# A change to a kernel

A Trainium2 kernel in Tile. Each change is traced through the code before it is run; then its result is given, and at the end why.

## The inputs

From the reference program:

~~~python
D_MODEL = 1024
BATCH = 1
SEQ = 512
DEPTH = 1
PLE_DIM = 256
D_RG = D_MODEL // 2
RG_BLOCKS = 8
RG_BLOCK = D_RG // RG_BLOCKS
CONV_WIDTH = 4
RG_C = 8.0
D_HG = D_MODEL // 2
HG_HEAD_DIM = 128
HG_HEADS = D_HG // HG_HEAD_DIM
HG_CHUNK = 64
D_MIX = D_RG + D_HG
D_IN = 2 * D_RG + 4 * D_HG
EPS = 1e-6
DEPTH_2 = 4
CTX_LEN = 256
GRID_W = 64
N_MIXERS = 3
N_CONV_LAYERS = (DEPTH_2 + 2) // N_MIXERS
N_RWKV_LAYERS = (DEPTH_2 + 1) // N_MIXERS
N_ATTN_LAYERS = DEPTH_2 // N_MIXERS
CONV_WIDTH_2 = 31
RWKV_HEAD = 64
RWKV_HEADS = D_MODEL // RWKV_HEAD
DECAY_LORA = 64
ICLR_LORA = 64
ATTN_HEAD = 128
ATTN_Q_HEADS = D_MODEL // 64
ATTN_KV_HEADS = ATTN_Q_HEADS // 2
ATTN_GROUP = ATTN_Q_HEADS // ATTN_KV_HEADS
ATTN_QW = ATTN_Q_HEADS * ATTN_HEAD
ATTN_KVW = ATTN_KV_HEADS * ATTN_HEAD
Q_BLOCK = 128
ROPE_THETA = 10000.0
AXIS_DIM = ATTN_HEAD // 2
NORM_EPS = 1e-6
LN_EPS = 1e-5
GN_EPS = 64e-5
_drawn_inputs = setup_inputs
def setup_inputs(seed=0):
    out = dict(first_inputs(seed))
    for name, value in second_inputs(seed + 1).items():
        if name != "x":
            out[name + "_2"] = value
    return out
def setup_inputs(seed=0):
    import zlib
    import numpy as np
    out = dict(_drawn_inputs(seed))
    spreads = {}
    factors = {'conv_b': 2.735,
     'rg_ba': 8.0,
     'rg_bx': 6.442,
     'hg_lb': 8.0,
     'ple_norm_w': 2.824,
     'b_ple_gate': 2.79,
     'norm_g_2': 2.88,
     'conv_db_2': 4.808,
     'conv_ln_g_2': 5.447,
     'conv_ln_b_2': 6.332,
     'rwkv_w1_2': 8.0,
     'rwkv_w2_2': 8.0,
     'rwkv_a0_2': 3.354,
     'rwkv_a1_2': 2.955,
     'rwkv_a2_2': 2.873,
     'rwkv_ln_g_2': 8.0,
     'rwkv_ln_b_2': 8.0,
     'attn_q_g_2': 8.0,
     'attn_k_g_2': 8.0,
     'final_g_2': 2.864}
    for name, (base, spread) in spreads.items():
        noise = np.random.default_rng([zlib.crc32(name.encode()), seed]).standard_normal(out[name].shape)
        drawn = base * np.exp(spread * noise) if base else spread * noise
        out[name] = jnp.asarray(drawn.astype(out[name].dtype))
    for name, factor in factors.items():
        out[name] = (out[name] * factor).astype(out[name].dtype)
    return out
~~~

## The kernel

This version passes the check below. Parts that the changes do not touch are left out, as marked.

~~~python
import math
from contextlib import ExitStack
import numpy as np
import concourse.bass as bass
import concourse.tile as tile
from concourse import mybir
from concourse._compat import with_exitstack
F32 = mybir.dt.float32
F32R = mybir.dt.float32r
AF = mybir.ActivationFunctionType
ALU = mybir.AluOpType
AX = mybir.AxisListType
PSUM = bass.MemoryType.PSUM
DRAM = bass.MemoryType.DRAM
P = 128
D = 1024
T = 512
TC = 256
TA = T + TC
KT = D // P
# ... lines 21 to 34 left out
CB=4
# ... lines 36 to 41 left out
PEK=((2,4,6,7),(3,6,7))
# ... lines 43 to 58 left out
class K:
# ... lines 60 to 68 left out
    def pool(self, es, name, bufs=1, **kw):
        return es.enter_context(self.tc.tile_pool(name=name, bufs=bufs, **kw))
# ... lines 71 to 88 left out
    def open_w(self, bufs=WB, **kw):
# ... lines 90 to 111 left out
    def _load_cols(self, pool, g0, g1):
        nc = self.nc
        for g in range(g0, g1):
            r0, r1 = g * P, min(NCOL, (g + 1) * P)
            rows = pool.tile([P, P], F32, name="rows")
            for name, cnt in VECS:
# ... lines 118 to 120 left out
                src = self.ins[name]
                nd = len(src.shape)
                if nd > 1:
                    src = src.rearrange(" ".join("abcd"[:nd]) + " -> (" + " ".join("abcd"[:nd]) + ")")
                src = src.rearrange("(r p) -> r p", p=P)
# ... lines 126 to 153 left out
    def linear_fm(self, ps, w, c0, xh, xl, spans, kts=KT):
        self.matmul_fm(ps, self.wblock(w, 0, kts, c0, P), xh, xl, spans, kts)
    def matmul_fm(self, ps, wb, xh, xl, spans, kts=KT):
# ... lines 157 to 164 left out
    def linear_tm(self, w, c0, xh, xl, tiles, done, kts=KT, last=1):
        nc = self.nc
        pss = [self.mm() for _ in tiles]
# ... lines 168 to 197 left out
    def normed_T(self, X, gain, pool):
# ... lines 199 to 201 left out
        with self.tc.tile_pool(name="ntw", bufs=1) as work:
# ... lines 203 to 223 left out
    def first_block(self, X):
        nc, ins = self.nc, self.ins
        with ExitStack() as es:
            big = self.pool(es, "fb")
            mix = big.tile([P, KT, T], F32, name="mix")
            with ExitStack() as es2:
# ... lines 230 to 232 left out
                st = self.pool(es2, "fbs", bufs=12)
# ... lines 234 to 236 left out
                def a4(name, shape=(P, 2, T)):
                    return st.tile(list(shape), F32, name=name, tag="a4")
# ... lines 239 to 331 left out
                sc = [work.tile([P, 2, P], F32, name=f"sc{i}") for i in range(2)]
# ... lines 333 to 440 left out
        with ExitStack() as es2:
            st = self.pool(es2, "ple")
# ... lines 443 to 453 left out
            pp = st.tile([P, 4, D], F32, name="pp")
# ... lines 455 to 474 left out
    def silu_c(self):
        nc = self.nc
        self.mods, self.mraw, self.mods_read, self.mods_done, self.mods_out, self.mods_to = {}, [], 0, 0, 0, 0
        self.sc = self.const.tile([P, KT, 32], F32, name="sc")
# ... lines 479 to 481 left out
        for s, nm in enumerate(("c_2", "c_ctx_2")):
# ... lines 483 to 498 left out
        ps = self.ptr.tile([P, 512], F32, name="tr")
# ... lines 500 to 507 left out
        ps = self.ptr.tile([P, 512], F32, name="tr")
# ... lines 509 to 549 left out
    def mod_norm_T(self, segs, gs, sh, out):
        nc = self.nc
        with self.tc.tile_pool(name="mnw", bufs=1) as work:
# ... lines 553 to 568 left out
    def hT_split(self, segs, gs, sh, pool):
# ... lines 570 to 573 left out
        with self.tc.tile_pool(name="hsw", bufs=2) as work:
# ... lines 575 to 589 left out
    def conv_layer(self, i, X, XC):
# ... lines 591 to 604 left out
        with ExitStack() as es:
            es2 = es.enter_context(ExitStack())
            hp = self.pool(es2, "cvh", side="right")
            hh, hl = self.hT_split(segs, gs, sh, hp)
# ... lines 609 to 624 left out
            shift = yp.tile([P, W], F32, name="shift")
# ... lines 626 to 638 left out
            with es2:
# ... lines 640 to 649 left out
                def gated(kt):
                    pb, pa = proj(1, kt), proj(0, kt)
# ... lines 652 to 681 left out
                def conv_dve(kt, yp_):
# ... lines 683 to 687 left out
                    if kt == 0:
# ... lines 689 to 691 left out
                        for q in range(ns):
                            nc.scalar.activation(shift[:, offs[q]:offs[q] + lens[q]], ps[q][:, :lens[q]], AF.Copy, scale=float(KT))
                    nc.vector.tensor_tensor(acc, acc, shift, ALU.subtract)
                def sums_of(kt):
                    for q in range(ns):
                        rhs, sl = [], slice(offs[q], offs[q] + lens[q])
# ... lines 698 to 706 left out
                on_pe, ops = PEK[ns - 1], {}
                for kt in range(KT):
                    yp_ = gated(kt)
                    if kt in on_pe:
                        ops[kt] = spread(kt, yp_)
# ... lines 712 to 715 left out
                    if kt - 1 in on_pe:
                        conv_pe(kt - 1, *ops[kt - 1])
# ... lines 718 to 720 left out
                conv_pe(KT - 1, *ops[KT - 1])
                sums_of(KT - 2)
                gate(KT - 1)
            with ExitStack() as es2:
# ... lines 725 to 735 left out
                stat = [[self.mm(), self.mm()] for _ in range(ns)]
                for q in range(ns):
                    sv = ssb[:, offs[q]:offs[q] + lens[q]]
                    nc.scalar.activation(sv, sums[q][:, :lens[q]], AF.Copy)
# ... lines 740 to 743 left out
                def norm(k, a, b, eng):
# ... lines 745 to 750 left out
                    nc.scalar.activation(hi[:, k, a:b], y, AF.Copy)
# ... lines 752 to 757 left out
                for a, b, s1, s2 in chunks:
                    nc.scalar.activation(mean[:, a:b], s1, AF.Copy)
# ... lines 760 to 769 left out
                for nh in range(2):
                    nsl = slice(nh * 512, (nh + 1) * 512)
# ... lines 772 to 776 left out
    def final(self, X, out):
        nc = self.nc
        with ExitStack() as es:
            st = self.pool(es, "fin", bufs=2)
            fw = self.bcast_row("fg", self.ins["final_g_2"], st)
            rstd = self.rms_rstd(X, 4, st)
# ... lines 783 to 786 left out
    def rwkv_layer(self, X, XC):
        nc, ins, tc = self.nc, self.ins, self.tc
        NP, H = 8, 16
# ... lines 790 to 793 left out
        k_d, rn_d = dram("k_d", (NP, P, TA)), dram("rn_d", (H, TA))
        r_d = dram("r_d", (NP, P, TA))
        f_d, ar_d = [[dram(f"{n}{d}_d", (12, P, NP, 2, 64)) for d in range(2)] for n in ("f", "ar")]
        pc_d = dram("pc_d", (2, P, NP, 12))
        vc_d, bv_d, g_d = [dram(n, (TA, D)) for n in ("vc_d", "bv_d", "g_d")]
        o_d = [dram(f"o{d}_d", (TA, D)) for d in range(2)]
        WH = 770
        spans = [(0, 256), (258, 770)]
        lens = [256, 512]
        dst = [(0, 256), (256, 768)]
        hs = [slice(0, 64), slice(64, 128)]
# ... lines 805 to 825 left out
        selr = fp.tile([P, KT * H], F32R, name="selr")
        nc.vector.tensor_copy(selr, kca[:, KC["sel"]:KC["sel"] + KT * H])
        sel = lambda p: selr[:, H * p:H * (p + 1)]
# ... lines 829 to 843 left out
        bon = lp.tile([P, 6, H], F32, name="bon")
        pcs = lp.tile([P, 2, NP, 12], F32, name="pcs")
# ... lines 846 to 857 left out
        def lerped(n, first=False):
            his, los = [], []
            for k in range(KT):
# ... lines 861 to 863 left out
                his.append(lerp.tile([P, WH], F32R, name="lhi"))
                los.append(lerp.tile([P, WH], F32R, name="llo"))
                lerp_k(n, k, his[k], los[k])
            return (lambda k: his[k]), (lambda k: los[k])
        def low_rank():
            for nm, n, outs in (("rwkv_w1_2", 1, t1), ("rwkv_a1_2", 4, a1)):
                raw = self.raw_w()
                rv = raw[:, :KT * P].rearrange("p (k c) -> p k c", k=KT)
                for d in range(2):
                    nc.sync.dma_start(rv[:, :, d * 64:(d + 1) * 64], ins[nm][0, d].rearrange("(k p) c -> p k c", p=P))
                wh, wl = self.split_w(raw[:, :KT * P], KT * P)
                wh, wl = [t[:, :KT * P].rearrange("p (k c) -> p k c", k=KT) for t in (wh, wl)]
                ps = [self.mm() for _ in spans]
                for k in range(KT):
                    hi, lo = [feat(nm2, i, (P, WH)).bitcast(F32R) for nm2, i in (("F", 5), ("AR", 6))]
# ... lines 879 to 887 left out
                for q, (a, b) in enumerate(dst):
                    nc.scalar.activation(t[:, a:b], ps[q][:, :lens[q]], AF.Tanh if n == 1 else AF.Copy)
                hi = feat("F", 5, (P, WH))[:, :TA].bitcast(F32R)
                nc.gpsimd.tensor_scalar(hi, t, 1.0, 1.0, ALU.mult, ALU.mult)
                for d in range(2):
                    nc.scalar.activation(outs[d][hs[0]], hi[hs[d]].bitcast(F32), AF.Copy)
                    nc.vector.tensor_tensor(outs[d][hs[1]], t[hs[d]], hi[hs[d]].bitcast(F32), ALU.subtract)
                yield
        def proj_fm(nm, n, done, first=False, between=None):
            xh, xl = lerped(n, first)
            for m in range(KT):
                ps = [self.mm() for _ in spans]
                self.linear_fm([ps[q][:, :lens[q]] for q in range(2)], ins[nm][0], m * P, xh, xl, spans)
                t = stg.tile([P, TA], F32, name="so", bufs=2)
                for q, (a, b) in enumerate(dst):
                    nc.scalar.activation(t[:, a:b], ps[q][:, :lens[q]], AF.Copy)
# ... lines 904 to 908 left out
        nps = [self.ptr.tile([P, 512], F32, name="tr") for _ in range(2)]
        def done_k(p, t):
            DQ(nc, 0).dma_start(k_d[p], t)
            sq = stg.tile([P, WH], F32, name="l32", bufs=LT)[:, :TA]
            hi, lo = [feat(nm, i, (P, WH))[:, :TA].bitcast(F32R) for nm, i in (("F", 5), ("AR", 6))]
            nc.scalar.activation(sq, t, AF.Square, scale=self.col("rwkv_k_k_2", p))
            self.split_x(hi, lo, sq)
            for q, (a, b) in enumerate(dst):
                nc.tensor.matmul(nps[q][:H, :lens[q]], sel(p), hi[:, a:b], start=p == 0, stop=False)
                nc.tensor.matmul(nps[q][:H, :lens[q]], sel(p), lo[:, a:b], start=False, stop=p == NP - 1)
        proj_fm("rwkv_w_k_2", 2, done_k, True, low_rank())
        rn = stg.tile([P, TA], F32, name="so", bufs=2)[:H]
        for q, (a, b) in enumerate(dst):
            nc.scalar.activation(rn[:, a:b], nps[q][:H, :lens[q]], AF.Sqrt, bias=self.eps12[:H])
# ... lines 923 to 926 left out
        def part1(p, q, lw):
            u = Ctx()
            u.p, u.q, u.n, u.qs = p, q, 2 * p + q, slice(q * 384, (q + 1) * 384)
            u.r, u.k, u.kkh = feat("r", 0), feat("k", 1), feat("kkh", 2)
            nc.sync.dma_start(u.k, k_d[p][:, u.qs])
            for hh in range(2):
                nc.sync.dma_start(u.kkh[hs[hh]], rn_d[2 * p + hh, u.qs].partition_broadcast(64))
            nc.sync.dma_start(u.r, r_d[p][:, u.qs])
            u.tz, u.ta = [], []
            for i, x, bias, name, outs in ((0, t1, w0h, "tz", u.tz), (1, a1, a0h, "ta", u.ta)):
                pss = [self.ptr.tile([P, 512], F32, name="tr")[:, :384] for _ in range(2)]
                wh, wl = lw[i]
                for d in range(2):
                    nc.tensor.matmul(pss[d], wh[:, d, :], x[d][:, u.qs], start=True, stop=False)
                    nc.tensor.matmul(pss[d], wl[:, d, :], x[d][hs[0], u.qs], start=False, stop=True)
                    t = feat(name, 7 + i)
                    nc.scalar.activation(t, pss[d], AF.Tanh, scale=0.5, bias=bias[:, 8 * d + p:8 * d + p + 1])
                    outs.append(t)
            return u
        def part2(u):
# ... lines 947 to 949 left out
            for d in range(2):
# ... lines 951 to 959 left out
                nc.gpsimd.tensor_scalar(pcs[:, d, p, 6 * q:6 * q + 6].unsqueeze(2), Ed[:, :, en:en + 1], 1.0, 1.0,
                                        ALU.mult, ALU.mult)
                F, AR = [feat(nm, i, (P, WH))[:, :TA].rearrange("p (c f t) -> p c f t", f=2, t=64)
                         for nm, i in (("F", 5), ("AR", 6))]
                nc.vector.scalar_tensor_tensor(od(AR[:, :, 0, :]), Eex, -2.0, c3(u.kkh), ALU.mult, ALU.mult)
                nc.gpsimd.tensor_tensor(AR[:, :, 1, :], Ein, c3(u.r), ALU.mult)
# ... lines 966 to 969 left out
                u.kds.append(kd)
                nc.gpsimd.tensor_tensor(F[:, :, 1 - d, :], c3(kd), c3(tz), ALU.mult)
                nc.vector.scalar_tensor_tensor(ta, ta, 1.0, u.kkh, ALU.add, ALU.mult)
                nc.vector.tensor_tensor(od(F[:, :, d, :]), c3(ta), c3(tz), ALU.mult)
                for t, dst_ in ((F, f_d[d]), (AR, ar_d[d])):
# ... lines 975 to 985 left out
        def features(p):
            lw = []
            for src in (w2, a2):
# ... lines 989 to 991 left out
                for hh in range(2):
                    nc.sync.dma_start(w32[hs[hh]], src[:, :, p * P:(p + 1) * P])
                nc.gpsimd.tensor_scalar(wh, w32, 1.0, 1.0, ALU.mult, ALU.mult)
                nc.vector.tensor_tensor(wl, w32[hs[0]], wh[hs[0]].bitcast(F32), ALU.subtract)
                lw.append((wh, wl))
            for q in range(2):
                units.append(part1(p, q, lw))
# ... lines 999 to 1009 left out
        nc.sync.dma_start(pc_d.rearrange("d q n c -> q d n c"), pcs)
# ... lines 1011 to 1013 left out
        def group_norm(t, O, O1, bv, g, lng=None, eng=None):
            rows = slice(t * P, (t + 1) * P)
            n = 1 if eng is None else 2
            cs = [slice(i * D // n, (i + 1) * D // n) for i in range(n)]
            h3 = lambda t: t.rearrange("p (h v) -> p h v", v=64)
            for tl, src in ((O, o_d[0]), (O1, o_d[1]), (bv, bv_d), (g, g_d)):
                nc.sync.dma_start(tl, src[rows, :])
# ... lines 1021 to 1026 left out
            rs = self.small.tile([P, H], F32, name="gnr")
            for i, c in enumerate(cs):
                nc.vector.tensor_reduce(rs[:, i * H // n:(i + 1) * H // n], h3(O1[:, c]), axis=AX.X, op=ALU.add)
# ... lines 1030 to 1034 left out
            for i, c in enumerate(cs):
                r = rs[:, i * H // n:(i + 1) * H // n].unsqueeze(2).to_broadcast([P, H // n, 64])
                (eng or nc.vector).tensor_tensor(h3(O[:, c]), h3(O[:, c]), r, ALU.mult)
            for x, f in ((lng, ALU.mult), (bv, ALU.add)):
                for c in cs:
                    (eng or nc.vector).tensor_tensor(O[:, c], O[:, c], x[:, c], f)
            yield
            for c in cs:
                nc.gpsimd.tensor_tensor(O[:, c], O[:, c], g[:, c], ALU.mult)
        es = ExitStack()
        esf.close()
        b0, B = self.pool(es, "rwb0"), Ctx()
        kcb = b0.tile([P, self.NK - self.KA], F32, name="kcb")
        nc.sync.dma_start(kcb, ins["kconst"][:, self.KA:self.NK])
        kv = lambda nm, n: kcb[:, KC[nm] - self.KA:KC[nm] - self.KA + n]
        mask = kv("mask", 256).rearrange("p (d t) -> p d t", d=2)
        hb, hq = [[kv(nm, 2)[:, i:i + 1] for i in range(2)] for nm in ("hb", "hq")]
        order = [list(range(12)), [3, 2, 1, 0] + list(range(11, 3, -1))]
# ... lines 1053 to 1094 stand in the diff
            s.BK = [(B.pb if j % 2 else B.b1).tile([P, NP, P], F32, name=f"BK{d}{j % 2}") for d in range(2)]
# ... lines 1096 to 1113 stand in the diff
            for u in range(4):
                nc.tensor.transpose(ps[:, u * P:(u + 1) * P], s.F[d][:, 4 * g + u].rearrange("p f t -> p (f t)"), self.ident)
            nc.scalar.activation(s.BK[d][:, 4 * g:4 * g + 4, :], ps.rearrange("p (u t) -> p u t", u=4), AF.Copy)
        def blocks(j):
            s = st[j]
            Nt = b0.tile([P, 16, 2, 16], F32, name="Nt", tag="Xr", bufs=2)
            nc.vector.transpose(fl(Nt), fl(s.Df))
            s.Nb = b0.tile([P, 16, 16], F32, name="Nb")
            nc.vector.tensor_scalar(s.Nb, Nt[:, :, 1, :], hq[1], None, ALU.mult)
            nc.vector.scalar_tensor_tensor(s.Nb, Nt[:, :, 0, :], hq[0], s.Nb, ALU.mult, ALU.add)
        def rows(j, t0, t1):
            for t in range(t0, t1):
                tmp = b0.tile([P, 15, 15], F32, name="tmp")
                tv = tmp[:, :t, :t]
                nc.vector.tensor_tensor(tv, Xs[:, :t, :t].rearrange("p s r -> p r s"),
                                        st[j].Nb[:, t, :t].unsqueeze(1).to_broadcast([P, t, t]), ALU.mult)
                nc.vector.tensor_reduce(Xs[:, t, :t], tv, axis=AX.X, op=ALU.add)
        def back(j):
            s = st[j]
            s.Xq = []
            for tr in range(2):
                Xr = b0.tile([P, 16, 2, 16], F32, name="Xr", bufs=2)
# ... lines 1136 to 1138 left out
                Xq = b0.tile([P, 16, 2, 16], F32, name="Xq", bufs=2)
                nc.vector.transpose(fl(Xq), fl(Xr))
                s.Xq.append(Xq.rearrange("p t a u -> p u a t"))
        def expand(j):
            s = st[j]
            s.T = B.b1.tile([P, H, 64], F32, name="T")
            s.CX = B.b1.tile([P, H, 64], F32, name="CX", bufs=2)
            for o, x, b, eng in ((s.T, 1, 0, EXP[0]), (s.T, 1, 1, EXP[1]), (s.CX, 0, 0, EXP[2]), (s.CX, 0, 1, EXP[3])):
# ... lines 1147 to 1151 left out
        def first(j, g):
            s = st[j]
            ps = bank("pp")
            for u in range(8 * g, 8 * g + 8):
                for d in range(2):
                    nc.tensor.matmul(f64(ps)[hs[d], u % 8, :], s.SK[d][hs[d], u, 0:64], s.T[hs[d], u, :], start=True, stop=True)
            nc.scalar.activation(B.M[:, 8 * g:8 * g + 8, :], f64(ps), AF.Copy)
        def horner(j, it, g):
            s = st[j]
            ps = bank("pp")
            m, o = 48 - 16 * it, 16 + 16 * it
            for u in range(8 * g, 8 * g + 8):
                for d in range(2):
                    nc.tensor.matmul(f64(ps)[64 * d:64 * d + m, u % 8, o:], B.M[hs[d], u, 0:m], s.CX[hs[d], u, o:],
                                     start=True, stop=True)
            for d in range(2):
                rows = slice(64 * d, 64 * d + m)
                cx, v = s.CX[rows, 8 * g:8 * g + 8, o:], f64(ps)[rows, :, o:]
                if it == 0:
# ... lines 1171 to 1231 stand in the diff
                yield from group_norm(t, *buf, eng=nc.gpsimd)
                yield
                nc.sync.dma_start(y_d[t * P:(t + 1) * P, :], buf[0])
        normed = early_norm()
        def aside(j, i):
            for _ in range(NAS[i][j]):
                next(normed, None)
        def step(j):
            ch, p2, p1 = j >= 0, 0 < j + 1 < 12, j + 2 < 12
            sc = (lambda d, g: scores(j + 2, d, g)) if p1 else (lambda d, g: None)
            if p1:
                prep0(j + 2)
# ... lines 1244 to 1272 stand in the diff
            if p1:
                blocks(j + 2)
            for i in range(4):
                if p2:
                    horner(j + 1, 1 + i // 2, i % 2)
# ... lines 1278 to 1303 stand in the diff
            for d in range(2):
                for g in range(2):
                    tokens(0, d, g)
            back(0)
            expand(0)
            for g in range(2):
                first(0, g)
            for it in range(3):
                for g in range(2):
                    horner(0, it, g)
        vt = [0, 128, 258, 386, 514, 642]
        xh, xl = lerped(5)
        for nh in range(2):
            def done_g(j, t, ps, nh=nh):
# ... lines 1318 to 1322 left out
            if nh == T3:
# ... lines 1324 to 1327 left out
                B.b1 = self.pool(es, "rwb1")
                bp = self.pool(esl, "rwbp", side="right")
                B.M = B.b1.tile([P, H, 64], F32, name="M")
                ahead()
        vhi, vlo = [[lerp.tile([P, WH], F32R, name=n) for _ in range(KT)] for n in ("lhi", "llo")]
# ... lines 1333 to 1335 left out
        for nh in range(2):
# ... lines 1337 to 1339 left out
            def done_v(j, t, ps, nh=nh, lnb=lnb):
                cols = slice(nh * 512, (nh + 1) * 512)
                v = stg.tile([P, TA], F32, name="so", bufs=2)[:, :512]
                nc.scalar.activation(v, ps, AF.Copy)
                p3 = v.rearrange("p (h v) -> p h v", v=64)
                bc = lambda t: t.unsqueeze(2).to_broadcast([P, 8, 64])
                m = self.small.tile([P, 8], F32, name="vm")
                nc.vector.tensor_reduce(m, p3, axis=AX.X, op=ALU.add)
                nc.vector.tensor_scalar(m, m, 1.0 / 64.0, None, ALU.mult)
                vc = stg.tile([P, WH], F32, name="l32", bufs=LT)[:, :512].rearrange("p (h v) -> p h v", v=64)
                nc.vector.tensor_tensor(vc, p3, bc(m), ALU.subtract)
                DQ(nc, 3).dma_start(vc_d[j * P:(j + 1) * P, cols], vc.rearrange("p h v -> p (h v)"))
                nc.vector.tensor_tensor(p3, p3, bc(bon[:, j, 8 * nh:8 * nh + 8]), ALU.mult)
                nc.gpsimd.tensor_tensor(v, v, lnb, ALU.add)
                DQ(nc, 3).dma_start(bv_d[j * P:(j + 1) * P, cols], v)
            self.linear_tm(ins["rwkv_w_v_2"][0], nh * 512, xh, xl, vt, done_v)
        esl.close()
        self.close_w()
# ... lines 1358 to 1374 stand in the diff
                pass
        for j in range(MS, 12):
            step(j)
        lng = b0.tile([P, D], F32, name="lng", tag="SK00")
        nc.sync.dma_start(lng, ins["rwkv_ln_g_2"].rearrange("o n -> (o n)").partition_broadcast(P))
        for t in early[2:]:
            buf = [B.pb.tile([P, D], F32, name="rx", tag=tag) for tag in ("ro0", "ro1", "rbv", "rg")]
            for _ in group_norm(t, *buf, lng):
                pass
            nc.sync.dma_start(y_d[t * P:(t + 1) * P, :], buf[0])
        es.close()
        self.open_w(4)
        X, XC = self.open_stream(side="right"), self.open_ctx(side="right")
        with ExitStack() as es:
# ... lines 1389 to 1394 left out
            for t in early + late:
                rows = slice(t * P, (t + 1) * P)
                O = work.tile([P, D], F32, name="ro0", bufs=CB+1)
                if t in early:
                    nc.sync.dma_start(O, y_d[rows, :])
                else:
                    for _ in group_norm(t, O, *[work.tile([P, D], F32, name=n, bufs=CB) for n in ("ro1", "rbv", "rg")], lng):
                        pass
                for q in range(2):
# ... lines 1404 to 1406 left out
                    p3 = ps.rearrange("p (k t) -> p k t", k=4)
                    hv = hi[:, 4 * q:4 * q + 4, rows]
                    nc.scalar.activation(hv, p3, AF.Copy)
                    nc.vector.tensor_tensor(lo[:, 4 * q:4 * q + 4, rows], p3, hv.bitcast(F32), ALU.subtract)
# ... lines 1411 to 1414 left out
            for nh in range(2):
                nsl = slice(nh * 512, (nh + 1) * 512)
# ... lines 1417 to 1425 left out
    def attn_layer(self, X, XC):
# ... lines 1427 to 1433 left out
        with ExitStack() as esl:
# ... lines 1435 to 1437 left out
            hh, hl = self.hT_split([(XC, 2, 1), (X, 4, 0)], gs, sh, hp)
            self.close_stream()
            kvp = self.pool(esl, "atkv", side="right")
            kT = [kvp.tile([P, TA], F32, name="kT", bufs=8) for _ in range(8)]
            V = [kvp.tile([P, 6, HD], F32, name="V", bufs=8) for _ in range(8)]
# ... lines 1443 to 1445 left out
            hds = [Ctx() for _ in range(16)]
# ... lines 1447 to 1476 left out
            xh, xl = (lambda k: hh[:, k, :]), (lambda k: hl[:, k, :])
            with es_h:
# ... lines 1479 to 1482 left out
                for i, nm in enumerate(("attn_q_g_2", "attn_k_g_2")):
                    g = wk.tile([P, HD], F32, name=f"ag{i}", bufs=1)
                    nc.sync.dma_start(g, ins[nm].rearrange("o n -> (o n)").partition_broadcast(P))
                    c = wk.tile([P, 4, HD], F32, name=f"rc{i}", bufs=1)
                    s = wk.tile([P, 4, HD], F32, name=f"rs{i}", bufs=1)
                    nc.vector.tensor_tensor(c, rope[:, 0], g.unsqueeze(1).to_broadcast([P, 4, HD]), ALU.mult)
                    v5 = lambda t: t.rearrange("p t (a h d) -> p t a h d", a=2, h=2)
                    gv = g.rearrange("p (a h d) -> p a h d", a=2, h=2)
                    for hf in range(2):
                        nc.vector.tensor_tensor(v5(s)[:, :, :, hf, :], v5(rope[:, 1])[:, :, :, hf, :],
                                                gv[:, :, 1 - hf, :].unsqueeze(1).to_broadcast([P, 4, 2, 32]), ALU.mult)
                    tabs.append((c, s, g))
# ... lines 1495 to 1500 left out
                def rotate(ps, tab, t):
                    c, s, _ = tab
                    o = wk.tile([P, 4, HD], F32, name="rot")
                    u = wk.tile([P, 4, HD], F32, name="rot2")
                    p3 = ps.rearrange("p (h d) -> p h d", h=4)
                    nc.vector.tensor_tensor(o, p3, c[:, t, :].unsqueeze(1).to_broadcast([P, 4, HD]), ALU.mult)
                    v5 = lambda x: x.rearrange("p h (a z d) -> p h a z d", a=2, z=2)
                    sv = s[:, t, :].rearrange("p (a z d) -> p a z d", a=2, z=2)
                    for hf in range(2):
                        nc.vector.tensor_tensor(v5(u)[:, :, :, hf, :], v5(p3)[:, :, :, 1 - hf, :],
                                                sv[:, :, hf, :].unsqueeze(1).to_broadcast([P, 4, 2, 32]), ALU.mult)
# ... lines 1512 to 1519 left out
                for nh in range(2):
                    def done_k(j, t, ps, nh=nh):
                        rk = self.small.tile([P, 4], F32, name="rk")
                        stats(ps, rk)
                        rb = rk.unsqueeze(2).to_broadcast([P, 4, HD])
                        if j < 2:
                            o = wk.tile([P, 4, HD], F32, name="rot")
                            nc.vector.tensor_tensor(o, ps.rearrange("p (h d) -> p h d", h=4),
                                                    tabs[1][2].unsqueeze(1).to_broadcast([P, 4, HD]), ALU.mult)
# ... lines 1529 to 1532 left out
                        for h in range(4):
                            nc.scalar.activation(kT[4 * nh + h][:, t:t + P], pt[:, h * P:(h + 1) * P], AF.Copy)
                    self.linear_tm(w_in, QW + nh * 512, xh, xl, tiles, done_k)
                for nh in range(2):
                    def done_v(j, t, ps, nh=nh):
                        for h in range(4):
                            nc.scalar.activation(V[4 * nh + h][:, j, :], ps[:, h * HD:(h + 1) * HD], AF.Copy)
                    self.linear_tm(w_in, QW + KW + nh * 512, xh, xl, tiles, done_v)
                for g4 in range(4):
                    def done_q(j, t, ps, g4=g4):
# ... lines 1543 to 1545 left out
                        nc.scalar.activation(qs, transposed(o).rearrange("p (h t) -> p h t", h=4), AF.Copy)
# ... lines 1547 to 1561 left out
            with ExitStack() as es:
# ... lines 1563 to 1577 left out
                def softmax(hd, t):
                    u = hds[hd]
                    ps = psc.tile([P, 2, 512], F32, name="sc")
                    ts_ = slice(t * P, (t + 1) * P)
                    for z in range(2):
                        zs = slice(z * 384, (z + 1) * 384)
# ... lines 1584 to 1590 left out
                    sc = rq[:, t, hd:hd + 1]
                    nc.vector.tensor_scalar(nb, mx, sc, -1.0, ALU.mult, ALU.mult)
                    pr = ab.tile([P, TA], F32, name="pr", bufs=8)
                    sm = self.small.tile([P, 1], F32, name="sm")
                    nc.scalar.activation(pr.rearrange("p (z k) -> p z k", z=2), ps[:, :, :384], AF.Exp, scale=sc, bias=nb,
# ... lines 1596 to 1598 left out
                    u.prob.append(pr)
                def probs(hd, kt):
# ... lines 1601 to 1605 left out
                    nc.scalar.activation(u.th, pt, AF.Copy)
                    nc.vector.tensor_tensor(u.tl, pt, u.th.bitcast(F32), ALU.subtract)
                def values(hd, kt, th, tl):
# ... lines 1609 to 1614 left out
                    if kt == 5:
# ... lines 1616 to 1621 left out
                        for a, n, hi, lo in parts(hd):
                            nc.scalar.activation(hi, g4[:, a:a + n], AF.Copy)
# ... lines 1624 to 1642 left out
            X = self.open_stream()
            for t in range(4):
                nc.sync.dma_start(X[:, t, :], xd[:, t, :])
            with ExitStack() as es:
# ... lines 1647 to 1649 left out
                for nh in range(2):
                    nsl = slice(nh * 512, (nh + 1) * 512)
# ... lines 1652 to 1655 left out
def make_consts():
# ... lines 1657 to 1661 left out
    def add(name, a):
# ... lines 1663 to 1666 left out
        parts.append(a)
# ... lines 1668 to 1673 left out
    S, TT = s[:, None], t[None, :]
    same = (S // 16) == (TT // 16)
    m = np.zeros((P, 2, 2, 64))
    for d in range(2):
        isb = (h == d)[:, None]
        if d == 0:
            m[:, d, 0] = (S < TT) & ~(same & isb)
            m[:, d, 1] = S <= TT
        else:
            m[:, d, 0] = np.where(isb, (S < TT) & ~same, S > 63 - TT)
            m[:, d, 1] = np.where(isb, 63 - S >= TT, S >= TT)
    add("mask", m)
# ... lines 1686 to 1690 left out
def make_rope():
    rows = np.repeat(np.arange(T // 64), 64).astype(np.float32)
# ... lines 1693 to 1695 left out
    for a, pos in enumerate((rows, cols)):
        ang = (pos[:, None] * inv).astype(np.float32).astype(np.float64)
        for z in range(2):
            sl = slice(64 * a + 32 * z, 64 * a + 32 * z + 32)
# ... lines 1700 to 1706 left out
def build(tc, ins, out, taps=None, stages="F0123", test=None):
    k = K(tc, ins, taps)
    nc = tc.nc
    with k.es:
        k.setup()
        sd = dict(side="right") if stages[0] == "2" else {}
        X = k.open_stream(**sd)
# ... lines 1714 to 1719 left out
        if "F" not in stages:
# ... lines 1721 to 1725 left out
        XC = k.open_ctx(**sd)
        nc.sync.dma_start(XC, ins["ctx_2"].rearrange("o (t p) n -> p (o t) n", p=P))
        if "F" not in stages:
            k.mods_done = k.mods_read = k.mods_out = 24 * min(int(c) for c in stages + "3" if c != "F")
        if "0" in stages:
            if "F" not in stages:
# ... lines 1732 to 1734 left out
        if "1" in stages:
            X, XC = k.rwkv_layer(X, XC)
        if "2" in stages:
            X = k.attn_layer(X, XC)
# ... lines 1739 to 1770 left out
~~~

## The check

Each version is built for the chip and then run in the instruction-level simulator with its race detector on. The run must end, and the outputs must be finite and agree with the reference within bounds. A version can fail by a data race, a semaphore race, a deadlock, NaN or inf, wrong values, a read of memory that it has not written, or a refusal by the build. The simulator fills memory that was never written with NaN and refuses most reads of bytes that still belong to an earlier tile. Tile gives a tile its slot at its first write; tiles of one tag take their slots in the order in which the code first writes them, while other ready work may be reordered; a deadlock over slots is found when the kernel is built. The race detector takes semaphore waits and drains, with what follows from them, as order. Queue order serves between TensorE's matmuls and transposes, except in the row-tile case below; on another engine it does not order a compute instruction's write after an earlier compute instruction's read, whatever the distance. It also counts as data races, when nothing orders them, two engines on one PSUM bank and 32-partition quadrant, reads included; two matmuls from different row tiles of one tiling mode into one bank and quadrant; and two Pool instructions in which different Q7 cores both read or both write the same 16 partitions, the cores being counted from each operand's start partition. A wait on an engine's compute instruction covers its earlier compute instructions. Most reads of SBUF or PSUM bytes last written under another tensor's name are refused, padding included.

## Change 1, to the kernel above

~~~diff
--- before.py
+++ after.py
@@ -1053,42 +1053,24 @@
         def bank(pool):
             return B.__dict__[pool].tile([P, 512], F32, name="ps") if pool in B.__dict__ else self.ptr.tile([P, 512], F32, name="tr")
         f64 = lambda ps: ps.rearrange("p (u v) -> p u v", v=64)
-        ARz = [[], []]
-        def zeroed(pool, i):
-            for d in range(2):
-                t = pool.tile([P, NP, 2, P], F32, name=f"AR{d}{i}")
-                for hh in range(2):
-                    (nc.vector, nc.gpsimd)[d].memset(t[hs[hh], :, 1 - hh, :], 0.0)
-                ARz[d].append(t)
         fl = lambda t: t.rearrange("p t a u -> p (t a u)")
         st = [Ctx() for _ in range(12)]
         def load(j):
             s = st[j]
             s.c = [order[d][j] for d in range(2)]
-            s.F = []
+            s.F, s.AR = [], []
             for d in range(2):
-                F = (B.pb if j % 2 else b0).tile([P, NP, 2, 64], F32, name=f"F{d}{j % 2}")
-                nc.sync.dma_start(F, f_d[d][s.c[d]])
-                s.F.append(F)
-            s.AR = [ARz[d][j % 2] for d in range(2)]
-            for d in range(2):
-                for hh in range(2):
-                    nc.sync.dma_start(s.AR[d][hs[hh], :, hh, :], ar_d[d][s.c[d], hs[hh]].rearrange("p n a t -> p n (a t)"))
+                for nm, n, src, lst in (("F", 2, f_d, s.F), ("AR", 4, ar_d, s.AR)):
+                    t = (B.pb if j % n else b0).tile([P, NP, 2, 64], F32, name=f"{nm}{d}{j % n}")
+                    nc.sync.dma_start(t, src[d][s.c[d]])
+                    lst.append(t)
         def load_v(j):
             s = st[j]
             s.UV = []
             for d in range(2):
-                UV = B.pb.tile([P, H, 64], F32, name=f"UV{d}")
-                load_half(j, d, UV)
+                UV = B.pb.tile([P, H, 64], F32, name=f"UV{d}", bufs=2)
+                nc.sync.dma_start(UV[hs[1 - d]].rearrange("p u v -> p (u v)"), vc_d[s.c[d] * 64:(s.c[d] + 1) * 64, :])
                 s.UV.append(UV)
-        def load_half(j, d, t):
-            nc.sync.dma_start(t[hs[1 - d]].rearrange("p u v -> p (u v)"), vc_d[st[j].c[d] * 64:(st[j].c[d] + 1) * 64, :])
-        def state(j):
-            st[j].VS = [B.pb.tile([P, H, 64], F32, name=f"VS{d}", bufs=2) for d in range(2)]
-            for d in range(2):
-                load_half(j, d, st[j].VS[d])
-                if j == 0:
-                    nc.gpsimd.memset(st[j].VS[d][hs[d]], 0.0)
         def prep0(j):
             s = st[j]
             s.SK = [(B.pb if j % 3 else b0).tile([P, H, P], F32, name=f"SK{d}{j % 3}") for d in range(2)]
@@ -1096,18 +1078,19 @@
             s.Df = b0.tile([P, 16, 2, 16], F32, name="Df")
         def scores(j, d, g):
             s = st[j]
-            ps = bank("pp")
-            for u in range(2):
-                p = 2 * g + u
-                nc.tensor.matmul(ps[:, u * 256:(u + 1) * 256], s.F[d][:, p].rearrange("p f t -> p (f t)"),
-                                 s.AR[d][:, p].rearrange("p h t -> p (h t)"), start=True, stop=True)
-            p3 = ps.rearrange("p (u t) -> p u t", u=4)
-            gsl = slice(4 * g, 4 * g + 4)
-            for b in range(2):
-                rows = slice(64 * d + 32 * b, 64 * d + 32 * b + 32)
-                nc.scalar.activation(s.Df[rows, :, :, gsl].rearrange("p t a u -> p u a t"),
-                                     p3[rows, :, 32 * b:32 * b + 32].rearrange("p u (a t) -> p u a t", a=2), AF.Copy)
-            nc.vector.tensor_tensor(s.SK[d][:, gsl, :], p3, mask[:, d, :].unsqueeze(1).to_broadcast([P, 4, P]), ALU.mult)
+            pss = [bank("pp") for _ in range(2)]
+            for u in range(4):
+                for hh in range(2):
+                    nc.tensor.matmul(pss[hh][:, u * P:(u + 1) * P], s.F[d][hs[hh], 4 * g + u].rearrange("p f t -> p (f t)"),
+                                     s.AR[d][hs[hh], 4 * g + u].rearrange("p a t -> p (a t)"), start=True, stop=True)
+            for hh in range(2):
+                p3 = pss[hh].rearrange("p (u t) -> p u t", u=4)
+                gsl = slice(8 * g + hh, 8 * g + 8, 2)
+                for b in range(2):
+                    rows = slice(64 * d + 32 * b, 64 * d + 32 * b + 32)
+                    nc.scalar.activation(s.Df[rows, :, :, gsl].rearrange("p t a u -> p u a t"),
+                                         p3[rows, :, 32 * b:32 * b + 32].rearrange("p u (a t) -> p u a t", a=2), AF.Copy)
+                nc.vector.tensor_tensor(s.SK[d][:, gsl, :], p3, mask[:, d, :].unsqueeze(1).to_broadcast([P, 4, P]), ALU.mult)
         def tokens(j, d, g):
             s = st[j]
             ps = bank("pp")
@@ -1171,61 +1154,72 @@
                     nc.vector.tensor_tensor(cx, v, cx, ALU.add)
                 else:
                     nc.scalar.activation(cx, v, AF.Copy)
-        def shift(j):
+        def clear(ps):
+            nc.tensor.matmul(ps, zer[:, 0:P], zer, start=True, stop=False)
+        def chain_v(j):
             s = st[j]
-            s.R = B.pb.tile([P, H, 64], F32, name="Rd", bufs=2)
-            for d in range(2):
-                for hh in range(2):
-                    nc.gpsimd.tensor_scalar(s.SK[d][hs[d], hh::2, 0:64], s.AR[d][hs[hh], :, hh, 0:64], 1.0, 1.0, ALU.mult, ALU.mult)
-                    nc.gpsimd.tensor_scalar(s.R[hs[d], hh::2, :], s.AR[d][hs[hh], :, hh, 64:128], 1.0, 1.0, ALU.mult, ALU.mult)
-        def chain_g(j, g):
+            s.g = [bank("pch") for _ in range(2)]
+            for hh in range(2):
+                if j:
+                    clear(s.g[hh])
+                for p in range(NP):
+                    for d in range(2):
+                        nc.tensor.matmul(f64(s.g[hh])[hs[d], p, :], s.SK[d][hs[1 - d], 2 * p + hh, 0:64],
+                                         s.UV[d][hs[1 - d], 2 * p + hh, :], start=j == 0, stop=j == 0)
+        def chain_g(j):
+            s = st[j]
+            if j:
+                for p in range(NP):
+                    for hh in range(2):
+                        for d in range(2):
+                            nc.tensor.matmul(f64(s.g[hh])[hs[d], p, :], s.AR[d][hs[hh], p, 0, :], S[j % 2][hs[hh], d, p, :],
+                                             start=False, stop=p == NP - 1)
+            G = [B.pb.tile([P, NP, 64], F32, name="G", bufs=2) for _ in range(2)]
+            for hh in range(2):
+                nc.scalar.activation(G[hh], f64(s.g[hh]), AF.Copy)
+            return G
+        def chain_u(j, hh, G):
             s = st[j]
             ps = bank("pch")
-            for u in range(8 * g, 8 * g + 8):
+            for p in range(NP):
                 for d in range(2):
-                    nc.tensor.matmul(f64(ps)[hs[d], u % 8, :], s.SK[d][:, u, 0:64], s.VS[d][:, u, :], start=True, stop=True)
-            G = B.pb.tile([P, 8, 64], F32, name="G", bufs=2)
-            nc.scalar.activation(G, f64(ps), AF.Copy)
-            return G
-        def chain_u(j, g, G):
+                    nc.tensor.matmul(f64(ps)[hs[d], p, :], s.CX[hs[d], 2 * p + hh, :], G[hs[d], p, :], start=True, stop=True)
+            dst = [s.UV[d][hs[d], hh::2, :] for d in range(2)]
+            nc.scalar.activation(dst[0], f64(ps)[hs[0]], AF.Copy)
+            nc.vector.tensor_copy(dst[1], f64(ps)[hs[1]])
+        def chain_s(j, d):
             s = st[j]
             ps = bank("pch")
-            for u in range(8 * g, 8 * g + 8):
-                for d in range(2):
-                    nc.tensor.matmul(f64(ps)[hs[d], u % 8, :], s.CX[hs[d], u, :], G[hs[d], u % 8, :], start=True, stop=True)
-            dst = [s.UV[d][hs[d], 8 * g:8 * g + 8, :] for d in range(2)]
-            nc.scalar.activation(dst[0], f64(ps)[hs[0]], AF.Copy)
-            nc.vector.tensor_copy(dst[1], f64(ps)[hs[1]])
-        def chain_s(j, g):
+            for p in range(NP):
+                for hh in range(2):
+                    nc.tensor.matmul(f64(ps)[hs[hh], p, :], s.BK[d][:, p, hs[hh]], s.UV[d][:, 2 * p + hh, :], start=True, stop=True)
+            o, pcb = S[(j + 1) % 2][:, d], B.pc[:, d, :, s.c[d]].unsqueeze(2).to_broadcast([P, NP, 64])
+            if j:
+                nc.vector.tensor_tensor(o, f64(ps), S[j % 2][:, d], ALU.add)
+            nc.vector.tensor_tensor(o, o if j else f64(ps), pcb, ALU.mult)
+        def chain_o(j, part):
             s = st[j]
-            ps = bank("pch")
-            for u in range(8 * g, 8 * g + 8):
-                for d in range(2):
-                    nc.tensor.matmul(f64(ps)[hs[d], u % 8, :], s.BK[d][:, u // 2, hs[u % 2]], s.UV[d][:, u, :], start=True, stop=True)
+            if part == 0:
+                s.Os = B.pb.tile([P, H, 64], F32, name="Os")
+                s.ops = [bank("pch") for _ in range(2)]
+            if part < 2:
+                if j:
+                    clear(s.ops[part])
+                for p in range(NP):
+                    for d in range(2):
+                        nc.tensor.matmul(f64(s.ops[part])[hs[d], p, :], s.SK[d][:, 2 * p + part, 64:128], s.UV[d][:, 2 * p + part, :],
+                                         start=j == 0, stop=j == 0)
+                return
+            if j:
+                for p in range(NP):
+                    for hh in range(2):
+                        for d in range(2):
+                            nc.tensor.matmul(f64(s.ops[hh])[hs[d], p, :], s.AR[d][hs[hh], p, 1, :], S[j % 2][hs[hh], d, p, :],
+                                             start=False, stop=p == NP - 1)
+            for hh in range(2):
+                nc.scalar.activation(s.Os[:, hh::2, :], f64(s.ops[hh]), AF.Copy)
             for d in range(2):
-                o = st[j + 1].VS[d][hs[d], 8 * g:8 * g + 8, :]
-                pcb = B.pc[hs[d], :, 4 * g:4 * g + 4, s.c[d]].rearrange("p h n -> p n h").unsqueeze(3).to_broadcast([64, 4, 2, 64])
-                nc.vector.tensor_tensor(o, f64(ps)[hs[d]], s.VS[d][hs[d], 8 * g:8 * g + 8, :], ALU.add)
-                o = o.rearrange("p (n h) v -> p n h v", h=2)
-                nc.vector.tensor_tensor(o, o, pcb, ALU.mult)
-        def chain_o(j, g, part):
-            s = st[j]
-            if g == 0 and part == 0:
-                s.Os = B.pb.tile([P, H, 64], F32, name="Os")
-            if part == 0:
-                s.ops = bank("pch")
-            for u in range(8 * g + 4 * part, 8 * g + 4 * part + 4):
-                o = [f64(s.ops)[hs[d], u % 8, :] for d in range(2)]
-                for d in range(2):
-                    nc.tensor.matmul(o[d], s.SK[d][:, u, 64:128], s.UV[d][:, u, :], start=True, stop=j == 0)
-                if j:
-                    for d in range(2):
-                        nc.tensor.matmul(o[d], s.R[hs[d], u, :], s.VS[d][hs[d], u, :], start=False, stop=True)
-            if part:
-                nc.scalar.activation(s.Os[:, 8 * g:8 * g + 8, :], f64(s.ops), AF.Copy)
-                if g:
-                    for d in range(2):
-                        nc.sync.dma_start(o_d[d][s.c[d] * 64:(s.c[d] + 1) * 64, :], s.Os[hs[d]].rearrange("p u v -> p (u v)"))
+                nc.sync.dma_start(o_d[d][s.c[d] * 64:(s.c[d] + 1) * 64, :], s.Os[hs[d]].rearrange("p u v -> p (u v)"))
         def early_norm():
             for t in early[:2]:
                 buf = [B.pb.tile([P, D], F32, name=n) for n in ("ro0", "ro1", "rbv", "rg")]
@@ -1244,29 +1238,25 @@
             if p2:
                 expand(j + 1)
             if ch:
-                G = [chain_g(j, g) for g in range(2)]
+                G = chain_g(j)
             sc(0, 0)
             if ch:
-                chain_u(j, 0, G[0])
+                for hh in range(2):
+                    chain_u(j, hh, G[hh])
             sc(0, 1)
-            if ch:
-                chain_u(j, 1, G[1])
-            sc(0, 2)
-            sc(0, 3)
             if ch and j < 11:
-                chain_s(j, 0)
-            if ch and j < 11:
-                chain_s(j, 1)
+                load_v(j + 1)
+                for d in range(2):
+                    chain_s(j, d)
             for g in range(4):
                 if p2:
                     if g < 2:
                         first(j + 1, g)
                     else:
                         horner(j + 1, 0, g - 2)
-                sc(1, g)
+                if g % 2 == 0:
+                    sc(1, g // 2)
                 if g == 1:
-                    if p2:
-                        shift(j + 1)
                     if j + 3 < 12:
                         load(j + 3)
                     aside(j, 0)
@@ -1278,26 +1268,23 @@
                 if p1:
                     rows(j + 2, max(1, 4 * i), 4 * i + 4)
                     tokens(j + 2, i // 2, i % 2)
-                if ch:
-                    chain_o(j, i // 2, i % 2)
+                if ch and i < 3:
+                    chain_o(j, i)
                 if i == 2:
                     aside(j, 1)
             if p1:
                 back(j + 2)
-            if 0 <= j < 11:
-                load_v(j + 1)
-                if j < 10:
-                    state(j + 2)
+            if j < 11:
+                chain_v(j + 1)
             aside(j, 2)
         Xs = b0.tile([P, 16, 16], F32, name="Xs")
         nc.vector.memset(Xs, 0.0)
         nc.vector.memset(Xs.rearrange("p t r -> p (t r)")[:, 0:256:17], 1.0)
         def ahead():
-            zeroed(b0, 0)
             load(0)
             prep0(0)
             for d in range(2):
-                for g in range(4):
+                for g in range(2):
                     scores(0, d, g)
             blocks(0)
             rows(0, 1, 16)
@@ -1358,17 +1345,14 @@
         B.pb = self.pool(es, "rwb")
         B.pp = self.pool(es, "rwpp", bufs=4, space=PSUM)
         B.pch = self.pool(es, "rwch", bufs=4, space=PSUM)
-        zeroed(B.pb, 1)
         load(1)
         B.pc = B.pb.tile([P, 2, NP, 12], F32, name="pc")
-        for d in range(2):
-            for hh in range(2):
-                nc.sync.dma_start(B.pc[hs[d], hh], pc_d[d, hs[hh]])
+        nc.sync.dma_start(B.pc, pc_d.rearrange("d q n c -> q d n c"))
+        S = [B.pb.tile([P, 2, NP, 64], F32, name=f"S{i}") for i in range(2)]
+        zer = B.pb.tile([P, 512], mybir.dt.bfloat16, name="zer")
+        nc.gpsimd.memset(zer, 0.0)
         load_v(0)
-        state(0)
-        state(1)
         with tc.manual_schedule():
-            shift(0)
             for j in range(-1, MS):
                 step(j)
             for _ in normed:
~~~

### Trace

1. Hunks, in order.
- H1: `zeroed`, `ARz`, `load_half`, `state` go. `load` fills a plain `AR` tile [P,8,2,64], tag `AR{d}{j%4}`; `UV{d}` gets bufs=2.
- H2: `scores` takes two `pp` banks and issues K=64 matmuls on `hs[hh]`; g runs 0..1.
- H3: `shift` goes. New `clear`, `chain_v`; `chain_g/u/s/o` rewritten on `pch` (4 banks), with `S[0..1]`, `zer`, `B.pc`.
- H4, H5: `step` reordered; `load_v(j+1)` precedes `chain_s`; `chain_v(j+1)` ends the step.
- H6: `ahead` runs g over 2.
- H7: `B.pc` in one DMA; `S` and bf16 `zer` allocated; `zer` memset on GpSimd.

2. `scores`. Do row tiles share a bank? hh=0 reads partitions 0–63, hh=1 reads 64–127, so these are two row tiles; the output is `pss[hh]`, one bank each. lhsT [64,128], rhs [64,128], output [128,128] at columns u*128, four filling 512. Every matmul is start/stop, nothing accumulates. `gsl` for g=1, hh=1 is 9,11,13,15, head 2p+hh for p=4..7. All 16 heads of `SK` and `Df` are written. Before the `pp` pool exists, `bank` draws from `ptr`; the passing `nps` holds two live `tr` tiles, so two slots exist.

3. AR slots. `load(j+3)` is issued in step j under tag (j+3)%4. Its previous holder is AR(j−1), last read in `chain_o(j-1, 2)` in step j−1. AR(j), read later in step j, has tag j%4 and is not displaced. Space per partition: AR falls from 4×8 KiB to 8×4 KiB (equal); VS (16 KiB) and Rd (8 KiB) go; UV +8, S +8, zer +1. No growth.

4. `pch` slots, 4. End of step −1: `s.g` takes 2. Step 0: `chain_g` copies both out; `chain_u` takes 2 and copies out; `chain_s` 2, read by VectorE at once; `s.ops` 2, released in part 2; `chain_v(1)` 2. Each tile's readers precede the allocation four later, so no cycle. `G` has bufs=2 with both live until `chain_u`, enough.

5. Writers before first reads. `S[1]` is written by `chain_s(0,d)`: `o if j else f64(ps)` reads PSUM only at j=0; `S[0]` by `chain_s(1)` from `S[1]`. `chain_g` and `chain_o` read S only `if j`. j=11 reads `S[1]`, written by `chain_s(10)`. `UV[hs[1-d]]` comes from `load_v`, `UV[hs[d]]` from `chain_u` for both hh before `chain_s`. `chain_v` reads only the loaded half. With `shift` gone, `SK[d][hs[d],:,0:64]` is not read by the chain. `zer` is memset before `clear`. `B.pc[:, d, :, c]` has partitions (hh, key), matching S rows. No unwritten read.

6. Accumulation bits. `clear` is `matmul(ps, zer[:, 0:P], zer, start=True, stop=False)`: bf16 K=128, M=128, N=512, one bank. It writes zeros to all quadrants and columns and sets all bits. The Trainium skill, PSUM — Partial Sum Buffer, states that a matmul without first_mm adds where the bit is set. For j≥1 each region [hs[d], p] gets V term then S term, both start=False, giving the sum. For j=0 each region gets one start=True matmul. In `chain_o`, zero, then SK·UV (K=128), then r·S. Values match the old form.

7. Row tiles in `chain_v`. For fixed hh, the inner loop issues:
- d=0: operands `hs[1]` (rows 64–127), output `s.g[hh]` partitions 0–63, tile (64,0);
- d=1: operands `hs[0]` (rows 0–63), output partitions 64–127, tile (0,64).
Different row tiles, one bank, but quadrants 0–1 against 2–3. The check counts only the same bank and quadrant. The passing `chain_u` has the same shape, and the quadrant rule itself closes it inside `chain_v`.

8. Row tiles between `chain_v` and `chain_g`, j≥1. In `chain_g`: operands `s.AR[d][hs[hh], p, 0, :]` and `S[j%2][hs[hh], d, p, :]`, K=64, M=64, output `f64(s.g[hh])[hs[d], p, :]`. Row tile is hh. In `chain_v` the same region was written with row tile 1−d, also K=64, M=64, the same tiling mode. Table of region (hh,d):
- (0,0): v rows 64–127, g rows 0–63, differ;
- (0,1): v rows 0–63, g rows 0–63, same;
- (1,0): v 64–127, g 64–127, same;
- (1,1): v rows 0–63, g rows 64–127, differ.
So bank `s.g[0]` quadrants 0–1 and bank `s.g[1]` quadrants 2–3 are written by two row tiles of one mode. Queue order does not serve here. The question is whether a wait orders `chain_v(j)` before `chain_g(j)`.

9. What lies between. `chain_v(j)` closes step j−1, followed by `aside(j-1, 2)`, which issues norm work with no matmul. Step j opens with `prep0`, `expand(j+1)` and `chain_g(j)`. The first `chain_g` matmul waits for AR(j) (a DMA long done) and `S[j%2]`, written by VectorE in `chain_s(j-1)`. That VectorE op waited on the `chain_s` matmuls, which precede `chain_v(j)` in TensorE order, so the wait covers nothing of `chain_v(j)`. The write-after-write on `s.g[hh]` is TensorE to TensorE, which Tile orders by queue alone. No matmul with a wait on later work stands between the two: under `manual_schedule` the last `chain_v` matmul (hh=1, p=7, d=1) is followed directly by the first `chain_g` matmul. The last `chain_v` matmul writes region (1,1) from rows 0–63; `chain_g` p=0, hh=1, d=1, four instructions on, writes that bank and quadrants from rows 64–127. The Trainium skill, PSUM — Partial Sum Buffer, states that different row tiles may not access one bank at once, that software must synchronise them, and that such writes raise the collision error.

10. First occurrence. j=0 skips the `chain_g` matmuls. j=1: `chain_v(1)` at the end of step 0, `chain_g(1)` at the start of step 1. Could a wait on `S[1]` be raised later? VectorE's semaphore value needed is that of `chain_s(0)`, a fixed earlier tick; later VectorE work (`back`, `expand`) is not required by this matmul. The ScalarE copy of `s.g` comes after both writers and orders neither against the other. The pair is unordered, and repeats for j=2..11.

11. `chain_o`. Parts 0 and 1 use K=128, M=64, a different tiling mode from part 2 (K=64, M=64). In part 2 bank `s.ops[hh]` sees only row tile hh. `clear` is full-array. The rule does not fire here.

12. Two engines on one bank. `scores`: ScalarE and VectorE both read `pss[hh]`; Tile serialises same-bank pairs of two engines. `chain_u`: ScalarE on `hs[0]`, VectorE on `hs[1]`, disjoint quadrants. `chain_s`: one PSUM input, one SBUF input, legal. The four GpSimd ops of `shift` are gone; TensorE now depends on the AR DMA directly, which Tile tracks.

13. Weighing. Space, slots, initialisation and values hold. The fault is the pair of row tiles writing `s.g[0]` quadrants 0–1 and `s.g[1]` quadrants 2–3 across `chain_v(j)` and `chain_g(j)` with no wait, first at j=1. The lines of `step` between 1244 and the start are printed; an order added by the builder for row tiles is not shown. The forecast is a data race, a PSUM bank conflict between row tiles.

Verdict before the run: it fails with a data race (chance of passing: 17 in 100).

### Result

The version failed with a data race.

~~~text
PsumBankConflict: PSUM bank conflict (core 0): PE WRITE(ps_10749) and the earlier PE WRITE(ps_10749) both use PSUM bank 4, partitions 0-31, and nothing orders them: the earlier instruction is PE instruction #5956 and engine PE is only synchronized with PE instructions through #5883. PSUM collision: two Tensor Engine matmuls from different row tiles (stationary operands at SBUF partitions 64 and 0, tiling mode 64x64) write the same PSUM bank quadrant (partitions 0-63 and 0-63) without ordering. The PE array runs different row tiles of one tiling mode concurrently; on trn2 this is NRT error 1004 (PSUM_COLLISION) at 4 or more fp32 columns per matmul and silently wrong sums at 1-2 columns.
Prior Instruction I-10766 :  PE Matmult out=[dt.float32@ps_10749_set+448:[[512, 64], [1, 64]]] in=[dt.float32@UV0_10396_set+66432:[[1024, 64], [1, 64]], dt.float32@SK01_10116_set+132864:[[2048, 64], [1, 64]]] start_tensor_calc=False stop_tensor_calc=False tile_size=(64, 64) tile_position=(64, 0) 
Current Instruction I-10796 :  PE Matmult out=[dt.float32@ps_10749_set:[[512, 64], [1, 64]]] in=[dt.float32@S1_10107_set:[[1024, 64], [1, 64]], dt.float32@AR01_10098_set:[[1024, 64], [1, 64]]] start_tensor_calc=False stop_tensor_calc=False tile_size=(64, 64) tile_position=(0, 0) 
~~~

## Trying a fix

Steps 8 and 9 found it, in region (0,0): I-10766 is `chain_v(1)` for p=7, UV0 and SK01 from partition 64; I-10796 is `chain_g(1)`, S1 and AR01 from partition 0. Both write ps_10749, `s.g[0]`, unordered. The two terms need separate banks.

~~~diff
--- before.py
+++ after.py
@@ -1159,24 +1159,24 @@
         def chain_v(j):
             s = st[j]
-            s.g = [bank("pch") for _ in range(2)]
+            s.G = [B.pb.tile([P, NP, 64], F32, name="G", bufs=2) for _ in range(2)]
             for hh in range(2):
-                if j:
-                    clear(s.g[hh])
+                ps = bank("pch")
                 for p in range(NP):
                     for d in range(2):
-                        nc.tensor.matmul(f64(s.g[hh])[hs[d], p, :], s.SK[d][hs[1 - d], 2 * p + hh, 0:64],
-                                         s.UV[d][hs[1 - d], 2 * p + hh, :], start=j == 0, stop=j == 0)
+                        nc.tensor.matmul(f64(ps)[hs[d], p, :], s.SK[d][hs[1 - d], 2 * p + hh, 0:64],
+                                         s.UV[d][hs[1 - d], 2 * p + hh, :], start=True, stop=True)
+                nc.scalar.activation(s.G[hh], f64(ps), AF.Copy)
         def chain_g(j):
             s = st[j]
             if j:
+                pss = [bank("pch") for _ in range(2)]
                 for p in range(NP):
                     for hh in range(2):
                         for d in range(2):
-                            nc.tensor.matmul(f64(s.g[hh])[hs[d], p, :], s.AR[d][hs[hh], p, 0, :], S[j % 2][hs[hh], d, p, :],
-                                             start=False, stop=p == NP - 1)
-            G = [B.pb.tile([P, NP, 64], F32, name="G", bufs=2) for _ in range(2)]
-            for hh in range(2):
-                nc.scalar.activation(G[hh], f64(s.g[hh]), AF.Copy)
-            return G
+                            nc.tensor.matmul(f64(pss[hh])[hs[d], p, :], s.AR[d][hs[hh], p, 0, :], S[j % 2][hs[hh], d, p, :],
+                                             start=True, stop=True)
+                for hh in range(2):
+                    nc.vector.tensor_tensor(s.G[hh], f64(pss[hh]), s.G[hh], ALU.add)
+            return s.G
         def chain_u(j, hh, G):
             s = st[j]
~~~

Each state bank now sees only row tile `hh`; each `chain_v` bank sees different row tiles only on disjoint quadrants, and a copy's wait precedes slot reuse. `G` keeps two slots: `chain_u(j)` reads both before `chain_v(j+1)` writes the next. At most four `pch` banks are live at once, and SBUF space is unchanged. The main risk is a second fault in `chain_o`, hidden until now; the passing `chain_o` mixed the same tile modes. Chance of passing: 82 in 100.

The patched version passed the check.

The run confirms that no ordering fault remains and that the values stay in bounds, in the simulator; the patched version was not run on a chip. The patch cures the fault: the two terms no longer share a PSUM tile. It gives up the sum inside PSUM in `chain_g`, for one VectorE add per bank when `j` is at least 1. `chain_o` still accumulates in PSUM, and no other printed place shows the same slip.

## Why change 1 failed

The rule, stated in the message and in the Trainium skill, PSUM — Partial Sum Buffer: two matmuls from different row tiles of one tiling mode may not write one bank and quadrant without synchronisation. Before the change, each such region was written by one K=128 matmul over `VS`, so no pair of row tiles existed.

The skill reports error 1004 on trn2 for such writes at 4 or more fp32 columns, and these have 64, so a chip is exposed too.

The trace in hindsight. The forecast was right. Step 8 decided it, and step 10 named the first occurrence, j=1. Step 9 worked region (1,1), which `chain_g` meets three matmuls after the reported one. Step 3 is false at j=1: "last read in `chain_o(j-1, 2)`"; that read sits under `if j`, so AR(0) is last read in `scores(0, d, g)`. Step 12's "four GpSimd ops" is miscounted: `shift` issued eight per call, two for each of two `d` and two `hh`. Step 1 labels seven hunks where the diff prints six, since `ahead` shares the hunk at 1278. The outcome is unaffected. Step 9's "no matmul" in `aside` rested on left-out lines of `group_norm`, and step 2's two `ptr` slots were inferred from `nps`. The message settles step 13's doubt: the builder added no order. The patched version keeps `chain_o` unchanged and passes, which supports step 11 in the simulator only.

To carry over. When a change makes matmuls read only part of the 128 partitions, as in splitting a K=128 matmul into K=64 terms, tabulate for each bank and quadrant the operand start partition of every writer, accumulating or not, across function and loop-step boundaries. Two different starts in one tiling mode need a wait that covers the earlier matmul or an explicit drain between the two, or separate banks or quadrants.
